# A change to a kernel

A Trainium2 kernel in raw Bass. Each change is traced through the code before it is run; then its result is given, and at the end why.

## The inputs

From the reference program:

~~~python
D_MODEL = 1024
BATCH = 1
SEQ = 512
DEPTH = 4
DEC_BATCH = 8
DEC_SEQ = 4
PAST_LEN = 256
PAGE_SIZE = 128
N_MIXERS = 3
N_HG_LAYERS = (DEPTH + 2) // 3
N_AT_LAYERS = (DEPTH + 1) // 3
N_RW_LAYERS = DEPTH // 3
HG_HEADS = 8
HG_DK = 128
HG_DV = D_MODEL // HG_HEADS
HG_FDIM = HG_HEADS * HG_DK
HG_CHUNK = 64
HG_F_MIN = 1e-30
AT_HEADS = 8
AT_HD = D_MODEL // AT_HEADS // 2
AT_QBLK = 128
SUBLN_EPS = 1e-5
RW_HEAD = 64
RW_HEADS = D_MODEL // RW_HEAD
RW_DECAY_LORA = 64
RW_AAA_LORA = 64
RW_GATE_LORA = 128
RW_GN_EPS = 64e-5
D_FF = 256 * ((8 * D_MODEL + 3 * 256 - 1) // (3 * 256))
RMS_EPS = 1e-6
kernel_name = 'hybrid_hgrn2_diffattn_rwkv7_decode_step'
~~~

The reference program's inputs, by name, type and shape:

~~~text
x_prompt: float32 [1, 512, 1024]
x_sample: float32 [8, 4, 1024]
cache_k: float32 [1, 20, 128, 8, 128]
cache_v: float32 [1, 20, 128, 8, 128]
page_table: int32 [8, 2]
state_hgrn: float32 [2, 8, 8, 128, 128]
state_rwkv: float32 [1, 8, 16, 64, 64]
state_shift: float32 [1, 8, 1024]
norm_mix: float32 [4, 1024]
norm_ffn: float32 [4, 1024]
final_norm: float32 [1024]
ffn_w_in: float32 [4, 1024, 5632]
ffn_w_out: float32 [4, 2816, 1024]
hg_w_in: float32 [2, 1024, 4096]
hg_lb_raw: float32 [4, 1024]
hg_norm: float32 [2, 1024]
hg_w_out: float32 [2, 1024, 1024]
at_w_in: float32 [1, 1024, 3072]
at_lam: float32 [1, 4, 64]
at_subln: float32 [1, 128]
at_w_out: float32 [1, 1024, 1024]
rw_mix: float32 [1, 6, 1024]
rw_w_rkv: float32 [1, 3, 1024, 1024]
rw_w0: float32 [1, 1024]
rw_w1: float32 [1, 1024, 64]
rw_w2: float32 [1, 64, 1024]
rw_a0: float32 [1, 1024]
rw_a1: float32 [1, 1024, 64]
rw_a2: float32 [1, 64, 1024]
rw_g1: float32 [1, 1024, 128]
rw_g2: float32 [1, 128, 1024]
rw_k_k: float32 [1, 1024]
rw_k_a: float32 [1, 1024]
rw_r_k: float32 [1, 16, 64]
rw_ln_w: float32 [1, 1024]
rw_ln_b: float32 [1, 1024]
rw_w_o: float32 [1, 1024, 1024]
~~~

## The kernel

This version passes the check below. Parts that the changes do not touch are left out, as marked.

~~~python
import math
from contextlib import ExitStack
import numpy as np
import concourse.bass as bass
from concourse import mybir
F32 = mybir.dt.float32
I32 = mybir.dt.int32
F32R = mybir.dt.float32r
ALU = mybir.AluOpType
ACT = mybir.ActivationFunctionType
AX = mybir.AxisListType
D = 1024
P = 128
KC = D // P
NP_TOK = 512
NB, TB = 8, 4
NS_TOK = NB * TB
NT = NP_TOK + NS_TOK
HALF = NT // 2
# ... lines 20 to 28 left out
NCH = NP_TOK // CH
LEVELS = 8
# ... lines 31 to 34 left out
HD = 64
# ... lines 36 to 38 left out
PAGES = 2
# ... lines 40 to 44 left out
V_W0, V_A0, V_KK, V_KA, V_RK, V_LNW, V_LNB, V_LB, V_SHIFT = 17, 18, 19, 20, 21, 22, 23, 24, 28
NV = 36
CONSTS = [("ident", P), ("ones", P), ("blocks", P), ("slopes", HEADS), ("bmask", NB),
# ... lines 48 to 60 left out
def constants():
    c = np.zeros((P, NCONST + NAT_CONST), np.float32)
    def put(name, a):
        o, w = CO[name]
        a = np.asarray(a, np.float32).reshape(-1, w)
        c[:a.shape[0], o:o + w] = a
    i = np.arange(P)
    put("ident", np.eye(P))
    put("ones", np.ones((P, P)))
    put("blocks", (i[:, None] // HD == i[None] // HD))
    put("slopes", np.tile(np.exp2(-8.0 * np.arange(1, HEADS + 1) / HEADS), (P, 1)))
    t = np.arange(NS_TOK)
# ... lines 73 to 78 stand in the diff
    r[NP_TOK::TB] = 0
    put("reset", np.tile(r, (P, 1)))
    s, u = np.arange(P)[:, None] % C2, np.arange(C2)[None]
    put("strict", s < u)
    put("incl", s <= u)
    row, key = np.arange(P)[:, None], np.arange(KEYS)[None]
    g, part, tt, new = row // NS_TOK, row % NS_TOK // TB, row % TB, key - PAST
    past = -(PAST + tt - key).astype(np.float64)
    bs = []
    for half in range(2):
        own = (new // TB == 4 * half + g) & (new % TB <= tt)
        both = np.where(key < PAST, past, np.where(own, -(tt - new % TB).astype(np.float64), NEG))
        bs.append(np.where(part < 2, both, 0.0))
    put("bs", np.concatenate(bs, 1))
    col = np.arange(P)[None]
    put("sel", (part < 2) & (col // NS_TOK == g) & (col % NS_TOK == tt))
    put("signs", np.concatenate([part == 0, part == 1], 1))
    j = np.arange(NP_TOK)[None] - (NP_TOK - P)
    q = np.arange(P)[:, None]
    put("dist", np.where(j <= q, -(q - j).astype(np.float64), NEG))
    lv = np.zeros((P, 6, 2, C2))
# ... lines 100 to 107 left out
    same = sb_ // TB == sa // TB
    up, low, inc = same & (sb_ < sa), same & (sb_ > sa), same & (sb_ <= sa)
    masks32 = np.zeros((P, 5 * NS_TOK))
# ... lines 111 to 133 left out
    def take(self, n):
        a = self.tensor[:, self.at:self.at + n]
        self.at += n
        assert self.at <= self.size, (self.at, self.size)
        return a
# ... lines 139 to 148 left out
def build(nc, T, depth=DEPTH):
    UB = unit_bases(depth)
    with ExitStack() as ctx:
        def sb(name, shape, dt=F32):
            return ctx.enter_context(nc.sbuf_tensor(name, shape, dt))
        S = Semaphores(nc, ctx)
# ... lines 155 to 160 left out
        rstd = sb("rstd", [P, NT])
# ... lines 162 to 166 left out
        scratch = sb("scratch", [P, 4])
# ... lines 168 to 174 left out
        PS = ctx.enter_context(nc.psum_tensor("ps", [P, 8, 512], F32))
# ... lines 176 to 179 left out
        def const(name, rows=P):
            o, w = CO[name]
            return consts[0:rows, o:o + w]
        def slot(k, c):
            return ring[:, k * SLOT + c * P:k * SLOT + (c + 1) * P]
        def acc(k):
            return PS[:, 2 * k:2 * k + 2, 0:HALF]
        def halves(ap):
            return ap.rearrange("p (a t) -> p a t", a=2)
        NCONST_LOADS = 5
        lamv = sb("lamv", [P, 4 * HD])
        pages = sb("pages", [1, NB * PAGES], I32)
        cell = sb("cell", [P, 64])
        ar = Arena(arena_r, SPLIT)
        hh, hl = (ar.take(KC * NT) for _ in range(2))
        wh = [ar.take(SLOT) for _ in range(2)]
        wl = [ar.take(SLOT) for _ in range(2)]
# ... lines 197 to 199 left out
        ar.at = shared
        ff_ah, ff_al = (ar.take(FU * NT) for _ in range(2))
# ... lines 202 to 205 left out
        ar = Arena(arena_t, ARENA)
        ar.take(ff_end)
        nm_acc = ar.take(NT)
# ... lines 209 to 221 stand in the diff
        ar.take(at_shared)
        at_q, at_k, at_v = (ar.take(NT) for _ in range(3))
        at_vt, at_vts = ar.take(NP_TOK), ar.take(P)
        at_rows = (NP_TOK, NP_TOK - P)
        at_sb = [H[:, 0:2 * NP_TOK], H[:, 2 * NP_TOK:2 * NP_TOK + 2 * at_rows[1]]]
        at_p = [[ar.take(w) for _ in range(2)] for w in at_rows]
# ... lines 228 to 233 left out
        at_kc, at_vc = ar.take(NB * PAGES * P), ar.take(NB * PAGES * P)
# ... lines 235 to 244 left out
        ar = Arena(arena_t, ARENA)
        ar.take(shared)
        rw_R, rw_K, rw_V = (ar.take(KC * NT) for _ in range(3))
        rw_hwa, rw_hg = ar.take(NT), ar.take(NT)
        rw_sh = ar.take(KC * 9)
        rw_ls, rw_lg = ([ar.take(P) for _ in range(2)] for _ in range(2))
        rw_lw = rw_R[:, 4 * NT:4 * NT + KC * 256]
        MW = N2 * C2
        rw_p, rw_bc, rw_kn, rw_pp, rw_rn, rw_k2, rw_be, rw_pi = (
            [b[:, n * NT:(n + 1) * NT] for b in (O, H)] for n in range(8))
        rw_y, rw_ml, rw_hv, rw_vx, rw_nx = ([b[:, 0:MW] for b in two] for two in (rw_k2, rw_be, rw_pi, rw_pp, rw_rn))
        rw_w = rw_ml
        ar = Arena(arena_t, ARENA)
# ... lines 258 to 265 left out
        rw_ms, rw_xs, rw_xts, rw_mls, rw_ys, rw_tms, rw_hvs, rw_wts, rw_ufm, rw_nutm = zip(*rw_small)
        out2 = (UB[LAYER_RW, "out"] + 2) % 4
        assert out2 < 3
        ar = Arena(ring, (out2 + 2) * SLOT)
        ar.take(out2 * SLOT)
        rw_st0, rw_st = ([ar.take(N2 * HD) for _ in range(2)] for _ in range(2))
        rw_sq = ar.take(NT)
# ... lines 273 to 286 left out
        def of_pair(area, h, t0=0, t1=NT):
            return area[:, h * NT + t0:h * NT + t1]
# ... lines 289 to 313 left out
        def _(sp):
# ... lines 315 to 420 left out
        def _(pe):
# ... lines 422 to 483 left out
            def hgrn(layer):
                L = "hg_"
                j = layer // 3
                before = ("dr_v", "dr_g", "dr_f", "dr_q")
                def project(h, first, last, head0=False):
                    for n in range(first, last):
# ... lines 490 to 492 left out
                            pe.wait_ge(S(L + "wl"), h * 4 + (KC * j + k + 1))
                        if head0 and k == 0:
                            pe.wait_ge(S(L + "hl"), 2 * KC * j + c + 1)
# ... lines 496 to 501 stand in the diff
                        if more:
                            project(h + 1, done[0], done[0] + n)
                            done[0] += n
                    ahead(3)
                    pe.wait_ge(S(L + "dr_v"), h + 1 + 1)
# ... lines 507 to 513 stand in the diff
                        if n:
                            ahead(2)
# ... lines 516 to 523 stand in the diff
                        mm.then_inc(S(L + "lvl_mm"), 1)
                        if not more and n:
                            out_block(0, n - 1)
                            if n > 1:
                                out_block(1, n - 2)
                    ahead(2)
                    if not more:
                        out_block(1, KC - 2)
# ... lines 532 to 538 stand in the diff
                    for c in range(NCH):
                        mm = pe.matmul(PS[:, 5, c * P:(c + 1) * P], hg_kt[:, c * P:(c + 1) * P],
                                       hg_vt[:, c * P:(c + 1) * P], start=True, stop=True)
# ... lines 542 to 549 stand in the diff
                    for c in range(NCH):
                        cs = slice(c * P, (c + 1) * P)
                        pe.matmul(PS[:, 4, cs], hg_vt[:, cs], hg_at[:, cs], start=True, stop=c == 0)
                        if c:
                            pe.matmul(PS[:, 4, cs], hg_s[:, (c - 1) * P:c * P], hg_qp[:, cs], start=False, stop=True)
                    pe.wait_ge(S(L + "s0_in"), h * 16 + 16)
                    pe.matmul(PS[:, 5, 0:NS_TOK], hg_vts[0:NS_TOK, :], hg_ats[0:NS_TOK, :], start=True, stop=False,
                              skip_group_check=True)
                    for b in range(NB):
                        bs = slice(b * TB, (b + 1) * TB)
                        mm = pe.matmul(PS[:, 5, bs], hg_s0[:, b * P:(b + 1) * P], hg_qp[:, NP_TOK + b * TB:NP_TOK + (b + 1) * TB],
                                       start=False, stop=b == NB - 1, skip_group_check=True)
# ... lines 562 to 600 left out
            def attention(layer):
                ident = const("ident")
                def keys(h, first, last, x_in=False):
# ... lines 604 to 613 left out
                def queries(h, first, last, head0=False):
# ... lines 615 to 643 left out
                def mix(h, more):
# ... lines 645 to 698 left out
                    pe.transpose(PS[0:NS_TOK, 1, 0:P], at_v[:, NP_TOK:NT], ident).then_inc(S("at_vt_mm"), 1)
# ... lines 700 to 702 left out
                    pe.wait_ge(S("at_kc_in"), (h + 1) * (16 * NB * PAGES))
# ... lines 704 to 735 left out
                    pe.wait_ge(S("at_vc_in"), (h + 1) * (16 * NB * PAGES))
                    for half in range(2):
# ... lines 738 to 740 left out
                        for pg in range(PAGES):
                            for g in range(4):
                                o, k0 = (half * PAGES + pg) * 16 + g * TB, ((4 * half + g) * PAGES + pg) * P
# ... lines 744 to 765 left out
            def rwkv(layer):
                base = UB[layer, "mix"]
                ident, blocks = const("ident"), const("blocks")
# ... lines 769 to 821 left out
                def key_norm(n, a):
                    pe.wait_ge(S("rw_prep_ev"), upto(PREP_EV, "kn_sq", n))
                    if n:
                        pe.wait_ge(S("rw_masked"), upto(MASKED, "smp", n - 1))
                    over_tokens(a, blocks, rw_rn[n % 2]).then_inc(S("rw_prep_mm"), 1)
# ... lines 827 to 836 left out
                def bonus(n, a):
# ... lines 838 to 840 left out
                    over_tokens(a, blocks, of_pair(rw_K, n)).then_inc(S("rw_prep_mm"), 1)
# ... lines 842 to 941 left out
                def sample_state(h):
                    s = h % 2
                    pe.wait_ge(S("rw_vx"), h + 1)
# ... lines 945 to 949 left out
                def mean(g):
# ... lines 951 to 953 left out
                    over_tokens(1, blocks, of_pair(rw_R, g)).then_inc(S("rw_gn_mm"), 1)
                def variance(g):
                    pe.wait_ge(S("rw_gn_ev"), upto(GN_EV, "sq", g))
                    over_tokens(1, blocks, rw_sq).then_inc(S("rw_gn_mm"), 1)
# ... lines 958 to 962 left out
                def pair(h):
                    s, n, g = h % 2, h + 1, h - 1
                    more, former = n < HEADS, g >= 0
# ... lines 966 to 1107 left out
        def _(act):
# ... lines 1109 to 1121 left out
            def hg_split(layer, h, n):
# ... lines 1123 to 1125 left out
                act.activation(wh[n % 2][:, 0:D], ring[:, k * SLOT:k * SLOT + D], ACT.Copy).then_inc(S("hg_wh"), 1)
            def at_split(layer, h, n):
                u = UB[layer, "mix"] + n
                act.wait_ge(S(f"slot_in{u % 4}"), h * 16 + 16 * (u // 4 + 1))
                act.activation(wh3[n][:, 0:D], ring[:, u % 4 * SLOT:u % 4 * SLOT + D], ACT.Copy).then_inc(S("at_wh"), 1)
            def rw_split(layer, n):
                u = UB[layer, "mix"] + n
                act.wait_ge(S(f"slot_in{u % 4}"), 16 * (u // 4 + 1))
                act.activation(wh[n % 2][:, 0:D], ring[:, u % 4 * SLOT:u % 4 * SLOT + D], ACT.Copy).then_inc(S("rw_wh"), 1)
# ... lines 1135 to 1158 left out
            def feed_forward(layer):
                base = UB[layer, "ff"]
                for s in range(2):
                    block0 = FC * layer + FU * s
                    def up(i, par, width, begin=False):
# ... lines 1164 to 1177 left out
                        act.activation(ff_ah[:, bass.ds((i * 2 + par) * NT, NT)], ff_gate[par], ACT.Copy).then_inc(S("ff_ah"), 1)
# ... lines 1179 to 1191 left out
            def hgrn(layer):
# ... lines 1193 to 1196 left out
                def raw(h, k, first=False):
# ... lines 1198 to 1201 left out
                    if k == 0:
                        act.wait_ge(S(L + "dr_f"), h + 1)
                        act.activation(hg_sgn, hg_sgp, ACT.Sigmoid, scale=-1.0)
                        act.activation(hg_sgp, hg_sgp, ACT.Sigmoid).then_inc(S(L + "ev_f"), 1)
                    if k == 1:
                        act.wait_ge(S(L + "dr_q"), h + 1)
                        act.activation(hg_qs, hg_qr, ACT.Sigmoid).then_inc(S(L + "ev_q"), 1)
                    if k == 3:
                        act.wait_ge(S(L + "dr_g"), h + 1 + 1)
                        act.activation(hg_gs, hg_gs, ACT.Sigmoid).then_inc(S(L + "ev_g"), 1)
# ... lines 1212 to 1218 stand in the diff
                    else:
                        for c in range(KC - 1):
# ... lines 1221 to 1227 stand in the diff
                    if not more:
                        high(L, V_HG + j, o3, hh, KC - 1)
                    act.wait_ge(S("norm_acc"), h + (sums(name_o) - j * HEADS))
# ... lines 1231 to 1248 left out
            def attention(layer):
# ... lines 1250 to 1254 left out
                def out_split(m):
# ... lines 1256 to 1258 left out
                    act.activation(wh[m % 2][:, 0:D], ring[:, u % 4 * SLOT:u % 4 * SLOT + D], ACT.Copy).then_inc(S("at_wh"), 1)
                def out_high(c):
                    act.activation(hh[:, c * NT:(c + 1) * NT], o3[:, c, :], ACT.Copy).then_inc(S("at_hh"), 1)
                def mix(h, more):
                    def probs(n):
                        keys = (NCH - n) * P
# ... lines 1265 to 1269 left out
                    def turned(n):
                        keys = (NCH - n) * P
# ... lines 1272 to 1274 left out
                        act.activation(at_at[n % 2][:, 0:keys], PS[:, 6, 0:keys], ACT.Copy).then_inc(S("at_pt_ev"), 1)
# ... lines 1276 to 1293 left out
                    act.activation(at_vts[0:NS_TOK, :], PS[0:NS_TOK, 1, 0:P], ACT.Copy).then_inc(S("at_vt_ev"), 1)
# ... lines 1295 to 1316 left out
                    act.activation(at_atn[0:NS_TOK, :], PS[0:NS_TOK, 6, 64:64 + 2 * P], ACT.Copy).then_inc(S("at_sat_ev"), 1)
# ... lines 1318 to 1340 left out
            def rwkv(layer):
                base = UB[layer, "mix"]
                root(norm_name(layer, "m"), 0)
                def high_part(src, c):
                    act.activation(hh[:, c * NT:(c + 1) * NT], of_pair(src, c), ACT.Copy).then_inc(S("rw_hh"), 1)
# ... lines 1346 to 1358 left out
                def key_root(n, a):
                    act.wait_ge(S("rw_prep_mm"), upto(PREP_MM, "kn", n))
                    act.activation(halves(rw_rn[n % 2]), acc(a), ACT.Sqrt).then_inc(S("rw_prep_ev"), 1)
                def decay(n, a):
# ... lines 1363 to 1365 left out
                    act.activation(halves(rw_p[n % 2]), acc(a), ACT.Sigmoid, bias=vec3[:, V_W0, n:n + 1]).then_inc(S("rw_prep_ev"), 1)
                def rate(n, a):
                    act.wait_ge(S("rw_prep_mm"), upto(PREP_MM, "a", n))
                    act.activation(halves(rw_be[n % 2]), acc(a), ACT.Sigmoid, bias=vec3[:, V_A0, n:n + 1]).then_inc(S("rw_prep_ev"), 1)
# ... lines 1370 to 1375 left out
                def matrix(n):
                    act.wait_ge(S("rw_mat_mm"), upto(MAT, "mt", n))
                    act.activation(rw_mt[n % 2], PS[:, 0, :], ACT.Copy).then_inc(S("rw_mt_ev"), 1)
# ... lines 1379 to 1388 left out
                def level(h, lv):
                    act.wait_ge(S("rw_y_mm"), 5 * h + lv)
                    act.activation(rw_y[h % 2], PS[:, 4, :], ACT.Copy).then_inc(S("rw_y_ev"), 1)
# ... lines 1392 to 1396 left out
                def sample_hw(h):
# ... lines 1398 to 1400 left out
                    act.activation(rw_wts[h % 2], PS[:, 5, 192:192 + NS_TOK], ACT.Copy).then_inc(S("rw_smp_ev"), 1)
                def sample_u(h):
                    act.wait_ge(S("rw_smp_mm"), upto(SMP_MM, "u", h))
                    act.activation(rw_ufm[h % 2], PS[:, 7, 0:NS_TOK], ACT.Copy).then_inc(S("rw_smp_ev"), 1)
# ... lines 1405 to 1409 left out
                def centre_square(g):
                    act.wait_ge(S("rw_oc"), g + 1)
                    act.wait_ge(S("rw_yb"), g)
                    act.activation(rw_sq, of_pair(rw_R, g), ACT.Square).then_inc(S("rw_gn_ev"), 1)
                def variance_root(g):
                    act.wait_ge(S("rw_gn_mm"), upto(GN_MM, "var", g))
                    act.activation(halves(rw_sq), acc(1), ACT.Sqrt, scale=1.0 / HD, bias=c_gn).then_inc(S("rw_gn_ev"), 1)
                def gates(g):
                    act.wait_ge(S("rw_gn_mm"), upto(GN_MM, "g", g))
                    act.activation(halves(of_pair(rw_V, g)), acc(0), ACT.Copy).then_inc(S("rw_gn_ev"), 1)
                def pair(h):
                    s, n, g = h % 2, h + 1, h - 1
                    more, former = n < HEADS, g >= 0
                    def state(c):
# ... lines 1424 to 1426 left out
                        act.activation(rw_st[s][:, c * HD:(c + 1) * HD], PS[:, 5, c * C2:c * C2 + HD], ACT.Copy).then_inc(S("rw_st"), 1)
# ... lines 1428 to 1449 left out
                    act.activation(rw_hv[s], PS[:, 6, :], ACT.Copy).then_inc(S("rw_hv_ev"), 1)
# ... lines 1451 to 1453 left out
                    act.activation(rw_nu[s], PS[:, 4, :], ACT.Copy, scale=-1.0).then_inc(S("rw_u0_ev"), 1)
                    act.wait_ge(S("rw_post_mm"), 2 * h + 2)
                    act.activation(rw_w[s], PS[:, 7, :], ACT.Copy).then_inc(S("rw_w_ev"), 1)
# ... lines 1457 to 1471 left out
                    act.activation(of_pair(rw_R, h, NP_TOK, NT), PS[:, 7, 128:128 + NS_TOK], ACT.Copy).then_inc(S("rw_o_ev"), 1)
                def out_split(m):
# ... lines 1474 to 1476 left out
                    act.activation(wh[m % 2][:, 0:D], ring[:, u % 4 * SLOT:u % 4 * SLOT + D], ACT.Copy).then_inc(S("rw_wh"), 1)
# ... lines 1478 to 1485 left out
                act.activation(halves(rw_hwa[0:HD, :]), PS[0:HD, 4:6, 0:HALF], ACT.Tanh).then_inc(S("rw_hidden"), 1)
                act.activation(halves(rw_hwa[HD:P, :]), PS[HD:P, 4:6, 0:HALF], ACT.Copy).then_inc(S("rw_hidden"), 1)
                unit(4)
                act.activation(halves(rw_hg), acc(3), ACT.Sigmoid).then_inc(S("rw_hidden"), 1)
# ... lines 1490 to 1549 left out
        def _(dve):
# ... lines 1551 to 1554 left out
            def add_squares(name, c):
                if c:
                    dve.wait_ge(S("norm_sq"), KC * nth(name) + c + 1)
                    dve.drain()
                    dve.tensor_tensor(nm_acc, nm_acc, nm_sq[c % 2], ALU.add).then_inc(S("norm_acc"), 1)
# ... lines 1560 to 1606 left out
            def feed_forward(layer):
                base = UB[layer, "ff"]
                for s in range(2):
                    block0 = FC * layer + FU * s
                    def up(i, par, width, begin=False):
# ... lines 1612 to 1623 left out
                        dve.tensor_tensor(halves(ff_lin[par]), acc(2 * par + 1), halves(rstd[:, :]), ALU.mult)
# ... lines 1625 to 1640 left out
                    for m in range(KC):
                        dve.wait_ge(S("unit_done"), base + n0 + m + 1)
                        xm = halves(X[:, m * NT:(m + 1) * NT])
                        dve.tensor_tensor(xm, xm, acc(2 + m % 2), ALU.add).then_inc(S("ff_x"), 1)
# ... lines 1645 to 1648 left out
            def hgrn(layer):
                L = "hg_"
                j = layer // 3
# ... lines 1652 to 1661 stand in the diff
                oml = lbt[:, 0:KC]
                dve.tensor_scalar(oml, lb, -1.0, 1.0, ALU.mult, ALU.add)
                hg_rest(layer, j * HEADS, 2)
# ... lines 1665 to 1670 left out
                def mix(h, more):
                    dve.tensor_copy(scratch[:, 1:2], lbt[:, bass.ds(h - j * HEADS, 1)])
                    dve.tensor_copy(scratch[:, 3:4], lbs[:, bass.ds(h + (layer - j) * KC, 1)])
                    dve.drain()
# ... lines 1675 to 1689 stand in the diff
                        dve.drain()
                        dve.wait_ge(S(L + "lvl_mm"), h * LEVELS + n + 1)
                        if n == 0:
                            dve.tensor_tensor(hg_qp, hg_q, hg_f, ALU.mult).then_inc(S(L + "lvl"), 1)
                        else:
# ... lines 1695 to 1697 left out
                            qv = hg_qp[:, 0:size].rearrange("p (m a b) -> p m a b", a=2, b=blk)
                            kv = hg_ks[:, 0:size].rearrange("p (m a b) -> p m a b", a=2, b=blk)
# ... lines 1700 to 1703 left out
                            dve.tensor_tensor(qv[:, :, 1, :], qv[:, :, 1, :],
                                              dv[:, :, 0:1].to_broadcast([P, m, blk]), ALU.mult)
                            dve.tensor_tensor(kv[:, :, 0, :], kv[:, :, 0, :],
# ... lines 1707 to 1712 stand in the diff
                                                PS[0:NS_TOK, 7 - n % 2, 0:NS_TOK])
                        cp = dve.copy_predicated(
                            hg_at.rearrange("p (c t) -> p c t", c=NCH),
                            hg_mask[:, n * P:(n + 1) * P].unsqueeze(1).to_broadcast([P, NCH, P]),
                            PS[:, 4 + n % 2, :].rearrange("p (c t) -> p c t", c=NCH))
                        if n == LEVELS - 1:
# ... lines 1719 to 1728 left out
                    for c in range(1, NCH):
                        dve.drain()
                        st = dve.scalar_tensor_tensor(hg_s[:, c * P:(c + 1) * P], hg_s[:, (c - 1) * P:c * P],
                                                      dprev[:, c:c + 1], PS[:, 5, c * P:(c + 1) * P], ALU.mult, ALU.add)
# ... lines 1733 to 1737 left out
                    dve.tensor_tensor(O[:, bass.ds((h - j * HEADS) * NT, NP_TOK)], PS[:, 4, :], hg_gs[:, 0:NP_TOK], ALU.mult)
                    dve.tensor_tensor(O[:, bass.ds((h - j * HEADS) * NT + NP_TOK, NS_TOK)], PS[:, 5, 0:NS_TOK],
                                      hg_gs[:, NP_TOK:NT], ALU.mult).then_inc(S(L + "out"), 1)
                    for b in range(NB):
                        bs = slice(b * P, (b + 1) * P)
# ... lines 1743 to 1751 left out
                    dve.tensor_tensor(nm_acc, nm_acc, nm_sq[0], ALU.add).then_inc(S("norm_acc"), 1)
# ... lines 1753 to 1756 left out
                for m in range(KC):
# ... lines 1758 to 1767 left out
                    dve.tensor_tensor(xm, xm, hg_f, ALU.add).then_inc(S(L + "x"), 1)
                    after_mixer(layer, m)
            def add_rows(L, h, base, d, accs, layer=None):
                if layer is not None:
                    ff_rest(layer, 0, 0, D)
                for m in range(KC):
# ... lines 1774 to 1778 left out
                    dve.tensor_tensor(xm, xm, acc(accs[m % len(accs)]), ALU.add).then_inc(S(L + "x"), 1)
# ... lines 1780 to 1786 left out
            def attention(layer):
# ... lines 1788 to 1808 left out
                def key_evict(h, first=False):
# ... lines 1810 to 1812 left out
                    dve.tensor_tensor(halves(at_k), acc(1), halves(rstd[:, :]), ALU.mult).then_inc(S("at_ev_k"), 1)
# ... lines 1814 to 1822 left out
                def mix(h, more):
                    def biased(n):
                        keys, par = (NCH - n) * P, n % 2
                        dve.wait_ge(S("at_score_mm"), h * NCH + n + 1)
                        sb_ = at_sb[par].rearrange("p (c k) -> p c k", c=2)[:, :, 0:keys]
                        dve.scalar_tensor_tensor(sb_, dist[:, NP_TOK - keys:].unsqueeze(1).to_broadcast([P, 2, keys]), c_slope,
                                                 PS[:, 4:6, 0:keys], ALU.mult, ALU.add).then_inc(S("at_scored"), 1)
# ... lines 1830 to 1833 left out
                    def mixed(n):
                        keys, par = (NCH - n) * P, n % 2
# ... lines 1836 to 1842 left out
                        dve.scalar_tensor_tensor(p0, p1, c_rl[par][:, 1:2], p0, ALU.mult, ALU.add).then_inc(S("at_mixed"), 1)
# ... lines 1844 to 1864 left out
                    dve.tensor_tensor(halves(at_v), acc(0), halves(rstd[:, :]), ALU.mult).then_inc(S("at_ev_v"), 1)
# ... lines 1866 to 1876 left out
                    dve.scalar_tensor_tensor(ss, at_const("bs").rearrange("p (c k) -> p c k", c=2), c_slope, PS[:, 4:6, 0:KEYS],
                                             ALU.mult, ALU.add).then_inc(S("at_scored"), 1)
# ... lines 1879 to 1901 left out
                    for n0, n1, bank in ((0, NCH, 7), (NCH, NCH + 2, 6)):
                        last = dve.tensor_tensor(at_os[:, n0 * P:n1 * P].rearrange("p (n v) -> p n v", v=P),
# ... lines 1904 to 1908 left out
                    else:
                        out_low(KC - 1)
                        for m in range(KC):
# ... lines 1912 to 1917 left out
                            dve.tensor_tensor(xm, xm, acc(m % 4), ALU.add).then_inc(S("at_x"), 1)
# ... lines 1919 to 1925 left out
            def rwkv(layer):
# ... lines 1927 to 1936 left out
                def gain(v, h):
                    return vec3[:, v, h:h + 1]
# ... lines 1939 to 1941 left out
                def low_part(src, k, c):
                    cs = slice(c * NT, (c + 1) * NT)
                    dve.wait_ge(S("rw_hh"), KC * k + c + 1)
                    dve.tensor_tensor(hl[:, cs], of_pair(src, c), hh[:, cs].bitcast(F32), ALU.subtract).then_inc(S("rw_hl"), 1)
                def keys(n):
                    dve.tensor_scalar(rw_kn[n % 2], of_pair(rw_K, n), gain(V_KK, n), None, ALU.mult).then_inc(S("rw_prep"), 1)
                def key_norm(n):
                    rn = rw_rn[n % 2]
                    dve.wait_ge(S("rw_prep_ev"), upto(PREP_EV, "kn_rt", n))
                    dve.tensor_scalar(rn, rn, 1e-12, None, ALU.max)
                    dve.drain()
                    dve.reciprocal(rn, rn)
# ... lines 1954 to 1980 left out
                def bonus(n, a):
                    dve.wait_ge(S("rw_prep_mm"), upto(PREP_MM, "bonus", n))
                    dve.tensor_tensor(halves(of_pair(rw_K, n)), acc(a), halves(of_pair(rw_V, n)), ALU.mult).then_inc(S("rw_prep"), 1)
# ... lines 1984 to 1986 left out
                def ends(n):
# ... lines 1988 to 1990 left out
                    for dst, src in ((rw_bc[s], rw_k2[s]), (rw_kn[s], rw_be[s])):
                        dve.tensor_tensor(chunks(dst[:, 0:NP_TOK], N2, C2), chunks(src[:, 0:NP_TOK], N2, C2),
                                          pc.to_broadcast([P, N2, C2]), ALU.mult)
                        last = dve.tensor_tensor(chunks(dst[:, NP_TOK:NT], NB, TB), chunks(src[:, NP_TOK:NT], NB, TB),
# ... lines 1995 to 2008 left out
                def masked(n, step, dst, bank, mask):
                    dve.wait_ge(S("rw_mat_mm"), upto(MAT, step, n))
                    dve.tensor_tensor(mat(dst), mat(PS[:, bank, :]), every(const(mask)), ALU.mult).then_inc(S("rw_masked"), 1)
                def sample_masked(n):
                    o = CO["masks32"][0]
                    dve.wait_ge(S("rw_mat_mm"), upto(MAT, "smp", n))
                    for rows in rw_rows:
                        last = dve.tensor_tensor(rw_ms[n % 2][rows, :], PS[rows, 1, 0:5 * NS_TOK], consts[rows, o:o + 5 * NS_TOK], ALU.mult)
# ... lines 2017 to 2029 left out
                def sample_second_level(h):
                    s = h % 2
                    dve.wait_ge(S("rw_smp_mm"), upto(SMP_MM, "xy", h))
                    for rows in rw_rows:
                        last = dve.tensor_tensor(rw_xts[s][rows, :], rw_xts[s][rows, :], PS[rows, 5, NS_TOK:2 * NS_TOK], ALU.subtract)
                    last.then_inc(S("rw_s_inv"), 1)
                def spread(dst, src):
                    rows = slice(0, HD + NS_TOK)
                    return dve.tensor_tensor(dst[rows, :].rearrange("p (b v) -> p b v", b=NB),
                                             src[rows, :].unsqueeze(1).to_broadcast([HD + NS_TOK, NB, HD]),
                                             const("bmask")[rows, :].unsqueeze(2).to_broadcast([HD + NS_TOK, NB, HD]), ALU.mult)
                def sample_state(h):
                    s = h % 2
                    st3 = rw_st0[s].rearrange("p (b v) -> p b v", b=NB)
                    dve.wait_ge(S("rw_dss_mm"), h + 1)
                    dve.tensor_tensor(st3, st3, chunk_ends(h)[1].to_broadcast([P, NB, HD]), ALU.mult)
                    dve.drain()
                    dve.tensor_tensor(rw_st0[s], rw_st0[s], PS[:, 5, :], ALU.add).then_inc(S("rw_state"), 1)
                def centred(g):
                    o = halves(of_pair(rw_R, g))
                    dve.wait_ge(S("rw_gn_mm"), upto(GN_MM, "mu", g))
                    dve.scalar_tensor_tensor(o, acc(1), -1.0 / HD, o, ALU.mult, ALU.add).then_inc(S("rw_oc"), 1)
                def normed(g):
                    o = of_pair(rw_R, g)
# ... lines 2054 to 2064 stand in the diff
                def pair(h):
                    s, n, g = h % 2, h + 1, h - 1
                    more, former = n < HEADS, g >= 0
# ... lines 2068 to 2075 left out
                    if more:
                        keys(n)
# ... lines 2078 to 2081 left out
                    update(1)
                    if former:
                        sample_state(g)
# ... lines 2085 to 2094 stand in the diff
                        decays(n)
                    update(4)
                    if former:
# ... lines 2098 to 2100 left out
                    eye, pc = every(const("eye64")), chunk_ends(h)[0]
                    dve.drain()
                    dve.tensor_tensor(mat(rw_at[s]), eye, pc.to_broadcast([P, N2, C2]), ALU.mult)
                    update(5)
                    if more:
                        operands(n)
                    dve.wait_ge(S("rw_gt_mm"), 2 * h + 1)
                    dve.tensor_tensor(rw_at[s], rw_at[s], PS[:, 7, :], ALU.subtract).then_inc(S("rw_at"), 1)
# ... lines 2109 to 2114 stand in the diff
                        normed(g)
                    if more:
# ... lines 2117 to 2123 stand in the diff
                        level_mask(n, 1).then_inc(S("rw_inv"), 1)
                    dve.wait_ge(S("rw_smp_ev"), upto(SMP_EV, "ut", h))
                    spread(rw_nx[s], rw_nutm[s]).then_inc(S("rw_vx"), 1)
# ... lines 2127 to 2133 left out
                def normed_input(c):
                    dve.scalar_tensor_tensor(h3[:, c, :], x3[:, c, :], vec3[:, V_MIX + layer, c:c + 1], rstd[:, :],
                                             ALU.mult, ALU.mult).then_inc(S("norm_h"), 1)
                normed_input(0)
                for c in range(KC):
# ... lines 2139 to 2143 left out
                    hs = h3[:, c, NP_TOK:NT].rearrange("p (b t) -> p b t", t=TB)
                    os_ = o3[:, c, NP_TOK:NT].rearrange("p (b t) -> p b t", t=TB)
                    dve.tensor_tensor(os_[:, :, 1:TB], hs[:, :, 0:TB - 1], hs[:, :, 1:TB], ALU.subtract)
                    dve.tensor_tensor(os_[:, :, 0], vec3[:, V_SHIFT:V_SHIFT + NB, c], hs[:, :, 0], ALU.subtract)
                    if c:
                        low_part(rw_K, 0, c - 1)
                    dve.drain()
                    mixed(0, rw_K, c).then_inc(S("rw_xm"), 1)
                low_part(rw_K, 0, KC - 1)
                sh = rw_sh.rearrange("p (c n) -> p c n", c=KC)
                dve.tensor_copy(sh[:, :, 0:1], h3[:, :, NP_TOK - 1:NP_TOK])
                dve.tensor_copy(sh[:, :, 1:9], h3[:, :, NP_TOK + TB - 1:NT:TB]).then_inc(S("rw_shift"), 1)
# ... lines 2156 to 2183 left out
                keys(0)
                rw_rest(layer, 18)
                key_norm(0)
# ... lines 2187 to 2205 left out
                sample_state(last)
                centred(last)
                out_rest(0)
# ... lines 2209 to 2214 stand in the diff
                low_part(rw_R, 3, KC - 1)
                for m in range(KC):
                    if m < KC - 2:
# ... lines 2218 to 2221 left out
                    xm = halves(X[:, m * NT:(m + 1) * NT])
                    dve.tensor_tensor(xm, xm, acc((0, 3, 1, 2)[m % 4]), ALU.add).then_inc(S("rw_x"), 1)
                    after_mixer(layer, m)
                dve.wait_ge(S("rw_sh_out"), 16)
            def lower_bounds():
# ... lines 2227 to 2233 left out
                dve.tensor_tensor(lbs[:, :].rearrange("p (l c) -> p l c", l=4), raw.rearrange("p (l c) -> p l c", l=4),
                                  mx.unsqueeze(1).to_broadcast([P, 4, KC]), ALU.subtract).then_inc(S("col_dve"), 1)
                dve.wait_ge(S("col_act"), 1)
                dve.tensor_tensor(sm, lbs[:, 0:KC], lbs[:, KC:2 * KC], ALU.add)
                for n in (2, 3):
                    dve.drain()
                    dve.tensor_tensor(sm, sm, lbs[:, n * KC:(n + 1) * KC], ALU.add)
# ... lines 2241 to 2243 left out
                dve.tensor_tensor(lbs[:, :].rearrange("p (l c) -> p l c", l=4), lbs[:, :].rearrange("p (l c) -> p l c", l=4),
                                  rs.unsqueeze(1).to_broadcast([P, 4, KC]), ALU.mult)
                dve.drain()
                dve.memset(lbs[:, 0:KC], 0.0)
                for n in (2, 3):
                    dve.drain()
                    dve.tensor_tensor(lbs[:, n * KC:(n + 1) * KC], lbs[:, n * KC:(n + 1) * KC],
# ... lines 2251 to 2256 stand in the diff
                    hg_rest(0, 0, c)
                low("hg_", 0, V_MIX, x3, hh, hl, c)
                add_squares("n0m", c)
# ... lines 2260 to 2265 left out
            dve.reciprocal(rstd[:, 0:NT // 4], rstd[:, 0:NT // 4]).then_inc(S("fin_r"), 1)
# ... lines 2267 to 2271 left out
        def _(pool):
# ... lines 2273 to 2369 left out
    rows = [a["norm_mix"], a["norm_ffn"], a["final_norm"][None], a["hg_norm"], a["rw_mix"][0]]
# ... lines 2371 to 2437 left out
~~~

## The check

Each version is built for the chip and then run in the instruction-level simulator with its race detector on. The run must end, and the outputs must be finite and agree with the reference within bounds. A version can fail by a data race, a semaphore race, a deadlock, NaN or inf, wrong values, a read of memory that it has not written, or a refusal by the build. The simulator fills memory that was never written with NaN and refuses most reads of bytes that still belong to an earlier tile. The race detector takes semaphore waits and drains, with what follows from them, as order. Queue order serves between TensorE's matmuls and transposes, except in the row-tile case below; on another engine it does not order a compute instruction's write after an earlier compute instruction's read, whatever the distance. It also counts as data races, when nothing orders them, two engines on one PSUM bank and 32-partition quadrant, reads included; two matmuls from different row tiles of one tiling mode into one bank and quadrant; and two Pool instructions in which different Q7 cores both read or both write the same 16 partitions, the cores being counted from each operand's start partition. A wait on an engine's compute instruction covers its earlier compute instructions. Most reads of SBUF or PSUM bytes last written under another tensor's name are refused, padding included.

## Change 1, to the kernel above

~~~diff
--- before.py
+++ after.py
@@ -73,6 +73,7 @@
     bmask = np.zeros((P, NB))
     for i0 in (0, HD):
         bmask[i0:i0 + NS_TOK] = t[:, None] // TB == np.arange(NB)[None]
+    bmask[NS_TOK:2 * NS_TOK, 0:NB // 2] = t[:, None] // TB == NB // 2 + np.arange(NB // 2)[None]
     put("bmask", bmask)
     r = np.ones(NT)
     r[:NP_TOK:C2] = 0
@@ -209,13 +210,14 @@
         nm_sq = [ar.take(NT) for _ in range(2)]
         ar = Arena(arena_t, ARENA)
         ar.take(shared)
-        hg_sgp, hg_sgn, hg_qs, hg_qr, hg_v, hg_gs = (ar.take(NT) for _ in range(6))
-        hg_f, hg_q, hg_qp, hg_ks = (ar.take(NT) for _ in range(4))
+        hg_sgp, hg_sgn, hg_qs, hg_qr = (ar.take(NT) for _ in range(4))
+        hg_v, hg_gs = ar.take(NT + NS_TOK), ar.take(NT)
+        hg_f, hg_q, hg_qp, hg_ks = (ar.take(w) for w in (NT, NT, NT, NT + NS_TOK))
         hg_d = ar.take(NT)
         hg_at, hg_ats = ar.take(NP_TOK), ar.take(NS_TOK)
         hg_vt, hg_vts = ar.take(NP_TOK), ar.take(P)
         hg_kt, hg_kts = ar.take(NP_TOK), ar.take(P)
-        hg_vx = ar.take(NB * P)
+        hg_vx = ar.take(NB // 2 * P)
         hg_s = ar.take(NCH * P)
         hg_s0 = ar.take(NB * P)
         ar = Arena(arena_t, ARENA)
@@ -496,6 +498,11 @@
                         mm = block_product(k % 2, k % 2, c, hh, hl, c == 0, c == KC - 1)
                         if c == KC - 1:
                             mm.then_inc(S("unit_done"), 1)
+                def level_tiles(n):
+                    if n == LEVELS - 1:
+                        return [((0, P // 2), (P // 2, P))]
+                    w = max(NS_TOK, 1 << n)
+                    return [((t, t + w), (t, t + w)) for t in range(0, P, w)]
                 def mix(h, more):
                     done = [0]
                     def ahead(n):
@@ -507,7 +514,7 @@
                     pe.wait_ge(S(L + "state"), h + 1)
                     for c in range(NCH):
                         pe.transpose(PS[:, 6, c * P:(c + 1) * P], hg_v[:, c * P:(c + 1) * P], const("ident"))
-                    pe.transpose(PS[0:NS_TOK, 7, 0:P], hg_v[:, NP_TOK:NT], const("ident")).then_inc(S(L + "vt_mm"), 1)
+                    pe.transpose(PS[0:2 * NS_TOK, 7, 0:P], hg_v[:, NP_TOK:NT + NS_TOK], const("ident")).then_inc(S(L + "vt_mm"), 1)
                     ahead(3)
                     pe.wait_ge(S(L + "vt_ev"), h + 1)
                     for n in range(LEVELS):
@@ -516,8 +523,10 @@
                         pe.wait_ge(S(L + "lvl"), h * (LEVELS + 1) + n + 1)
                         q = hg_q if n == 0 else hg_qp
                         for c in range(NCH):
-                            mm = pe.matmul(PS[:, 4 + n % 2, c * P:(c + 1) * P], hg_ks[:, c * P:(c + 1) * P],
-                                           q[:, c * P:(c + 1) * P], start=True, stop=True)
+                            for keys, queries in level_tiles(n):
+                                k0, k1, q0, q1 = (c * P + t for t in keys + queries)
+                                mm = pe.matmul(PS[keys[0]:keys[1], 4 + n % 2, q0:q1], hg_ks[:, k0:k1], q[:, q0:q1],
+                                               start=True, stop=True)
                         if n <= 2:
                             mm = pe.matmul(PS[0:NS_TOK, 7 - n % 2, 0:NS_TOK], hg_ks[:, NP_TOK:NT],
                                            q[:, NP_TOK:NT], start=True, stop=True)
@@ -532,7 +541,7 @@
                     pe.wait_ge(S(L + "lvl"), (h + 1) * (LEVELS + 1))
                     for c in range(NCH):
                         pe.transpose(PS[:, 6, c * P:(c + 1) * P], hg_ks[:, c * P:(c + 1) * P], const("ident"))
-                    pe.transpose(PS[0:NS_TOK, 7, 0:P], hg_ks[:, NP_TOK:NT], const("ident")).then_inc(S(L + "kt_mm"), 1)
+                    pe.transpose(PS[0:2 * NS_TOK, 7, 0:P], hg_ks[:, NP_TOK:NT + NS_TOK], const("ident")).then_inc(S(L + "kt_mm"), 1)
                     ahead(1)
                     pe.wait_ge(S(L + "kt_ev"), h + 1)
                     pe.wait_ge(S(L + "at"), h + 1)
@@ -542,8 +551,8 @@
                     mm.then_inc(S(L + "kv_mm"), 1)
                     pe.wait_ge(S(L + "vx"), h + 1)
                     for g in range(2):
-                        mm = pe.matmul(PS[:, 6 + g, :], hg_kts[0:NS_TOK, :], hg_vx[0:NS_TOK, g * 512:(g + 1) * 512],
-                                       start=True, stop=True)
+                        rows = slice(g * NS_TOK, (g + 1) * NS_TOK)
+                        mm = pe.matmul(PS[:, 6 + g, :], hg_kts[rows, :], hg_vx[rows, :], start=True, stop=True)
                     mm.then_inc(S(L + "kvs_mm"), 1)
                     ahead(3)
                     pe.wait_ge(S(L + "s"), h + 1)
@@ -1212,7 +1221,7 @@
                 def mix(h, more):
                     act.wait_ge(S(L + "vt_mm"), h + 1)
                     act.activation(hg_vt, PS[:, 6, :], ACT.Copy)
-                    act.activation(hg_vts[0:NS_TOK, :], PS[0:NS_TOK, 7, 0:P], ACT.Copy).then_inc(S(L + "vt_ev"), 1)
+                    act.activation(hg_vts[0:2 * NS_TOK, :], PS[0:2 * NS_TOK, 7, 0:P], ACT.Copy).then_inc(S(L + "vt_ev"), 1)
                     if more:
                         raw(h + 1, 0)
                         raw(h + 1, 1)
@@ -1221,7 +1230,7 @@
                             high(L, V_HG + j, o3, hh, c)
                     act.wait_ge(S(L + "kt_mm"), h + 1)
                     act.activation(hg_kt, PS[:, 6, :], ACT.Copy)
-                    act.activation(hg_kts[0:NS_TOK, :], PS[0:NS_TOK, 7, 0:P], ACT.Copy).then_inc(S(L + "kt_ev"), 1)
+                    act.activation(hg_kts[0:2 * NS_TOK, :], PS[0:2 * NS_TOK, 7, 0:P], ACT.Copy).then_inc(S(L + "kt_ev"), 1)
                     if more:
                         raw(h + 1, 2)
                     act.wait_ge(S(L + "out"), h + 1 + 1)
@@ -1652,10 +1661,13 @@
                 name_o = norm_name(layer, "o")
                 base = UB[layer, "mix"] - 4 * HEADS * j
                 def evict(h, k):
-                    dst, drained = ((hg_sgp, "dr_f"), (hg_qr, "dr_q"), (hg_v, "dr_v"), (hg_gs, "dr_g"))[k]
+                    dst, drained = ((hg_sgp, "dr_f"), (hg_qr, "dr_q"), (hg_v[:, 0:NT], "dr_v"), (hg_gs, "dr_g"))[k]
                     dve.drain()
                     dve.wait_ge(S("unit_done"), h * 4 + (base + k + 1))
-                    dve.tensor_tensor(halves(dst), acc(k % 2), halves(rstd[:, :]), ALU.mult).then_inc(S(L + drained), 1)
+                    last = dve.tensor_tensor(halves(dst), acc(k % 2), halves(rstd[:, :]), ALU.mult)
+                    if k == 2:
+                        last = dve.tensor_tensor(hg_v[:, NT:NT + NS_TOK], PS[:, 1, HALF - NS_TOK:HALF], rstd[:, NP_TOK:NT], ALU.mult)
+                    last.then_inc(S(L + drained), 1)
                 dve.memset(hg_at, 0.0)
                 dve.memset(hg_ats, 0.0)
                 lb = lbs[:, layer * KC:(layer + 1) * KC]
@@ -1675,15 +1687,15 @@
                     dve.wait_ge(S(L + "ev_f"), h + 1)
                     dve.wait_ge(S(L + "ev_q"), h + 1)
                     dve.tensor_scalar(hg_f, hg_sgp, scratch[:, 1:2], scratch[:, 3:4], ALU.mult, ALU.add)
-                    dve.tensor_scalar(hg_ks, hg_sgn, scratch[:, 1:2], None, ALU.mult)
+                    dve.tensor_scalar(hg_ks[:, 0:NT], hg_sgn, scratch[:, 1:2], None, ALU.mult)
                     dve.tensor_tensor(hg_q, hg_qs, hg_qr, ALU.mult)
                     dve.drain()
                     dve.tensor_scalar(hg_f, hg_f, F_MIN, None, ALU.max).then_inc(S(L + "lvl"), 1)
                     dve.wait_ge(S(L + "vt_ev"), h + 1)
                     dve.tensor_tensor(
-                        hg_vx[0:NS_TOK, :].rearrange("p (b v) -> p b v", b=NB),
-                        hg_vts[0:NS_TOK, :].unsqueeze(1).to_broadcast([NS_TOK, NB, P]),
-                        const("bmask", NS_TOK).unsqueeze(2).to_broadcast([NS_TOK, NB, P]),
+                        hg_vx[0:2 * NS_TOK, :].rearrange("p (b v) -> p b v", b=NB // 2),
+                        hg_vts[0:2 * NS_TOK, :].unsqueeze(1).to_broadcast([2 * NS_TOK, NB // 2, P]),
+                        const("bmask", 2 * NS_TOK)[:, 0:NB // 2].unsqueeze(2).to_broadcast([2 * NS_TOK, NB // 2, P]),
                         ALU.mult).then_inc(S(L + "vx"), 1)
                     dprev, doff = hg_f, 0
                     for n in range(LEVELS):
@@ -1707,6 +1719,8 @@
                                               dv[:, :, 1:2].to_broadcast([P, m, blk]), ALU.mult).then_inc(S(L + "lvl"), 1)
                             if n == 2:
                                 ds_ = dn[:, NP_TOK // 4:NT // 4]
+                            if n == 3:
+                                dve.tensor_copy(hg_ks[:, NT:NT + NS_TOK], hg_ks[:, NP_TOK:NT])
                             dprev = dn
                         if n <= 2:
                             dve.copy_predicated(hg_ats[0:NS_TOK, :], hg_mask[0:NS_TOK, n * P:n * P + NS_TOK],
@@ -2054,11 +2068,11 @@
                     dve.wait_ge(S("rw_gn_ev"), upto(GN_EV, "rt", g))
                     dve.reciprocal(rw_sq, rw_sq)
                     dve.drain()
-                    dve.tensor_tensor(o, o, rw_sq, ALU.mult)
-                    dve.drain()
-                    dve.tensor_scalar(o, o, gain(V_LNW, g), gain(V_LNB, g), ALU.mult, ALU.add)
-                    dve.drain()
-                    dve.tensor_tensor(o, o, of_pair(rw_K, g), ALU.add)
+                    dve.scalar_tensor_tensor(o, o, gain(V_LNW, g), rw_sq, ALU.mult, ALU.mult)
+                def gated(g):
+                    o = of_pair(rw_R, g)
+                    dve.drain()
+                    dve.scalar_tensor_tensor(o, o, gain(V_LNB, g), of_pair(rw_K, g), ALU.add, ALU.add)
                     dve.drain()
                     dve.wait_ge(S("rw_gn_ev"), upto(GN_EV, "g", g))
                     dve.tensor_tensor(o, o, of_pair(rw_V, g), ALU.mult).then_inc(S("rw_yb"), 1)
@@ -2085,10 +2099,12 @@
                     sample_first_level(h)
                     next_mask(2)
                     update(2)
+                    if more:
+                        key_norm(n)
                     next_mask(3)
-                    if more:
-                        key_norm(n)
                     update(3)
+                    if g >= 1:
+                        gated(g - 1)
                     sample_second_level(h)
                     next_mask(4)
                     if more:
@@ -2109,6 +2125,7 @@
                     dve.wait_ge(S("rw_gt_mm"), 2 * h + 2)
                     r = of_pair(rw_R, h, 0, NP_TOK)
                     dve.tensor_tensor(r, r, PS[:, 6, :], ALU.subtract).then_inc(S("rw_rd"), 1)
+                    spread(rw_vx[s], rw_tms[s][:, 0:HD])
                     if more:
                         bonus(n, 1)
                     if former:
@@ -2117,7 +2134,8 @@
                         first_level(n)
                         ends(n)
                         masked(n, "zkt", rw_zkt[n % 2], 2, "strict")
-                    spread(rw_vx[s], rw_tms[s][:, 0:HD])
+                    elif former:
+                        gated(g)
                     if more:
                         dve.drain()
                         dve.wait_ge(S("rw_mat_mm"), upto(MAT, "smp", n))
@@ -2209,6 +2227,7 @@
                 for c in range(2):
                     low_part(rw_R, 3, c)
                 normed(last)
+                gated(last)
                 for c in range(2, KC - 1):
                     low_part(rw_R, 3, c)
                 out_rest(1)
@@ -2251,6 +2270,7 @@
                                       lbs[:, (n - 1) * KC:n * KC], ALU.add)
                 dve.drain()
             dve.memset(scratch[:, 0:1], RMS_EPS)
+            dve.memset(PS[:, 4:6, :], 0.0)
             dve.wait_ge(S("x_in0"), 48)
             for c in range(KC):
                 if c < 2:
~~~

### Trace

1. The diff, hunk by hunk.
- `constants`: `bmask` rows 32:64, columns 0:4 now mark batches 4..7.
- Arena: `hg_v` and `hg_ks` grow by 32 columns, `hg_vx` shrinks from 1024 to 512.
- PE: `level_tiles(n)` is new; the `hg_v` and `hg_ks` sample transposes fill `PS[0:64, 7, 0:128]`; level matmuls in banks 4/5 become tiles, diagonal but for n = 7; `kvs_mm` matmuls read rows 0:32 and 32:64.
- ACT: `hg_vts`, `hg_kts` copies take 64 partitions.
- DVE `evict`: a second product into `hg_v[:, 544:576]` carries `dr_v`.
- DVE `mix`: `hg_vx` over 64 partitions; at `n == 3` a copy into `hg_ks[:, 544:576]`.
- RWKV DVE: `normed` splits into `normed` and `gated`; `key_norm` and `spread(rw_vx...)` move earlier; `rw_yb` moves into `gated`.
- Start: `dve.memset(PS[:, 4:6, :], 0.0)`.

2. Space and `bmask`. The HGRN arena changes by +32 +32 −512 columns, so it shrinks. RWKV `spread` reads `bmask` rows 0:96, so partitions 32:64 of `rw_vx` and `rw_nx` meet new ones. The matmuls that read `rw_vx` and `rw_nx` are left out.

3. Level tiles. n = 0..5 give w = 32: outputs at partitions 0, 32, 64, 96. n = 6 gives w = 64. n = 7 gives `PS[0:64, 5, c*128+64 : c*128+128]`. All contract over 128 partitions, so they are one row tile, and the Trainium skill (PSUM — Partial Sum Buffer) allows different column tiles on disjoint partitions of one bank. Each has `start=True` and nothing accumulates. `copy_predicated` reads the whole bank; off-diagonal bytes are defined by the new fp32 memset or by later full writes (`kv_mm` bank 5, output bank 4). Whether the mask selects only written blocks rests on `hg_mask`, which is left out. The PE waits that order its first write of banks 4/5 after the memset are partly left out; the `lvl` wait before the level matmuls covers it for these.

4. `hg_v` duplicate. `acc(0)` is banks 0:2, columns 0:272. Tokens 512..543 are bank 1, columns 240..271, which is `HALF - NS_TOK:HALF`. `dr_v` sits on the last instruction and covers the first. `pe.wait_ge(S(L + "dr_v"), h + 1 + 1)` precedes the transpose of columns 512:576, output 64 partitions.

5. `hg_ks` duplicate. The copy at n = 3 follows the `dve.drain()` at the top of that trip, so the sample keys of n ≤ 2 have landed. PE reads columns 544:576 after `lvl` reaches `(h + 1) * 9`, later than the n = 4 increment, which covers the copy. The next head rewrites `hg_ks[:, 512:544]` after the drain in `mix`.

6. `kvs_mm`. g = 0 reads rows 0:32 into bank 6, g = 1 rows 32:64 into bank 7: two row tiles, two banks, no shared bank. `hg_vx` row 32+t, block b holds v[t] for batch 4+b, matching the former columns 512:1024. Do the later row-tile-0 writes to bank 7 conflict? The next head's transpose stands behind `pe.wait_ge(S(L + "state"), h + 1)`; the `state` increment is left out.

7. `normed` and `gated`, values. (o·LNW)·rsq, then (o + LNB) + K, then ·V: the same expression. Calls: `gated(g - 1)` in pair(2..7) gives 0..5; `elif former` in pair(7) gives 6; the tail gives 7. Eight increments of `rw_yb`, in order. `gated` opens with a drain after the write in `normed`.

8. The moved `rw_yb`. Formerly `normed(g)` in pair(g+1) ended with the increment, so `rw_yb` = g+1 after pair(g+1). Now `gated(g)` raises it to g+1 only in pair(g+2), after `update(3)`. ACT has an unchanged wait:
`centre_square(g)`: `act.wait_ge(S("rw_oc"), g + 1)`, `act.wait_ge(S("rw_yb"), g)`.
In pair(h), g = h−1. h = 1: `rw_yb` ≥ 0, met. h = 2: needs 1, given by `gated(0)` in pair(2). Does `gated(g - 1)` precede `centred(g)` on DVE? The printed order is `update(3)`, `gated(g - 1)`, `update(4)`, `if former:` with the body left out (lines 2098 to 2100), and `normed(g)` later. The other printed `if former:` holds `sample_state(g)`, followed by a left-out stretch ending at line 2084. If `centred` stood earlier, ACT would still only stall until `gated(g - 1)`; a cycle needs a DVE step ahead of that increment, such as `update(2)`, `key_norm`, `next_mask(3)` or `update(3)`, to depend on ACT work behind `centre_square`. That order is left out. The wait protects `rw_sq`, last read in `normed(g - 1)`, which precedes `gated(g - 1)` on DVE, so the protection holds.

9. Lifetime of `rw_K`, `rw_V`, `rw_R` slice g. `gated(g)` reads `of_pair(rw_K, g)` (bonus result) and `of_pair(rw_V, g)` (written by ACT `gates(g)`, awaited with `upto(GN_EV, "g", g)`). Each pair has its own 544 columns, so the delay of one pair meets no printed overwrite. `gates` writes `rw_V` from `acc(0)`, and its drain of PSUM is unaffected. In the tail, `gated(last)` follows `low_part(rw_R, 3, 0..1)`, which wait on `rw_hh`; ACT's waits on `rw_yb` there are left out, and `rw_yb` already equals 7.

10. Moved `spread(rw_vx[s], rw_tms[s][:, 0:HD])`. `rw_vx[s]` aliases `rw_pp[s][:, 0:MW]`. It now runs straight after `rw_rd`, ahead of `bonus`, `normed`, `first_level`, `ends`, `masked`. Two questions follow. Is `rw_tms[s]` complete? Its writer and wait are left out; the waits passed over are `rw_prep_mm` "bonus", `rw_gn_ev` "rt" and "g", `rw_mat_mm` "zkt", and those inside `first_level`. Is `rw_pp[s]` or the former `rw_vx[s]` still read? `ends(n)` concerns pair n, whose parity differs from s. PE `sample_state(h − 2)` read this `rw_vx` buffer, and DVE `sample_state` waited on `rw_dss_mm` for it one pair earlier. In pair(7) and pair(0) many of those waits are skipped already (`more` false, `former` false), which narrows what the old position could have relied on, without closing it. The later `spread(rw_nx...)` carries `rw_vx` and covers this write.

11. Moved `key_norm(n)`. It now precedes `next_mask(3)`. It waits on "kn_rt", from ACT `key_root` after PE `key_norm`. A deadlock needs PE or ACT to place those behind work that needs `next_mask(3)`; both orders are left out. `next_mask(3)` is left out as well, so its overlap with `rw_rn` or `rw_kn` cannot be formed.

12. Weighing. No printed line gives a certain fault. The riskiest printed new accesses are the two row-tile matmuls, closed by `PS[:, 6 + g, :]`, and the whole-bank read in `copy_predicated`, closed by the memset of banks 4:6. Open risks: a race from the earlier `spread` (step 10), a cycle from `rw_yb` or `key_norm` (steps 8, 11), a row-tile conflict on bank 7 (step 6). The forecast is a pass, with a data race the likeliest alternative.

Verdict before the run: it passes the check (chance of passing: 62 in 100).

### Result

The version passed the check.

## Why change 1 passed

A near version read memory that it had not written, or went out of bounds:

~~~text
RuntimeError: Attempt to read data for psum tensor ps (id: 1) accessed memory that's partially uninitialized
~~~

From that version to this one:

~~~diff
--- before.py
+++ after.py
@@ -2271,4 +2271,5 @@
                 dve.drain()
             dve.memset(scratch[:, 0:1], RMS_EPS)
+            dve.memset(PS[:, 4:6, :], 0.0)
             dve.wait_ge(S("x_in0"), 48)
             for c in range(KC):
~~~

The place most exposed is the level loop. With `level_tiles(n)` each matmul writes only a tile of bank `4 + n % 2`: 32×32 diagonal blocks for n = 0..5, 64×64 for n = 6, and one 64×64 off-diagonal block per chunk for n = 7. The unchanged `copy_predicated` still names the whole bank, `PS[:, 4 + n % 2, :]`, 128 partitions by 512 columns. At n = 0 only 4 × 4 × 32 × 32 = 16384 of 65536 elements have been written by these matmuls. In the passing kernel, full 128×128 matmuls covered the bank before that read.

`dve.memset(PS[:, 4:6, :], 0.0)` defines both banks at the start, on the engine that later reads them, in fp32, a dtype the Trainium skill (PSUM — Partial Sum Buffer) allows for VectorE writes. Each level matmul has `start=True`, so it overwrites and adds nothing to the zeros.

The near version lacks only that line and stopped with "psum tensor ps (id: 1) accessed memory that's partially uninitialized". The rule comes from the message and the check: most reads of unwritten bytes are refused, and this one was. The message names no instruction; it is likely the first head's `copy_predicated` on bank 4. That the mask selects only freshly written tiles is shown by the simulator's values; the chip was not run.

The trace in hindsight. Step 3 decided it: the whole-bank read is closed by the new memset, and step 12 named that line. Step 5's "rewrites `hg_ks[:, 512:544]` after the drain in `mix`" is true, and that drain orders the DVE copy's read before the rewrite; for the PE transpose that reads `hg_ks` it gives no order, and the wait that does is left out. Two phrases of step 8 are false. No "left-out stretch ending at line 2084" follows `sample_state(g)`: that call is line 2084, and `sample_first_level(h)`, line 2085 in the diff, comes next. And `gated(g)` does not run "only in pair(g+2)": `gated(6)` runs in pair(7) and `gated(7)` in the tail, as step 7 says. Steps 2, 3 (`hg_mask`), 6 (`state`), 8, 9, 10 and 11 rested on left-out lines. The run settles, for the simulator, the early `spread`, the delayed `rw_yb`, the moved `key_norm` and the bank 7 row-tile doubt.

To carry over. When matmuls are narrowed to write only tiles of a PSUM bank, compare the written region with the full access pattern of every later reader, masked copies such as `copy_predicated` included, and find the line that defines the remaining bytes before the first read.
